# A change to a kernel

A Trainium2 kernel in Tile. Each change is traced through the code before it is run; then its result is given, and at the end why.

## The inputs

From the reference program:

~~~python
D_MODEL = 1024
BATCH = 1
SEQ = 1024
DEPTH = 2
GRID_W = 64
CTX_LEN = 256
EPS = 1e-6
N_MOD = 6
RET_HEADS = 4
RET_DK = 128
RET_DV = 128
RET_CHUNK = 128
ROPE_BASE = 10000.0
FNET_GROUPS = 4
FNET_CH = 128
DN_HEADS = 4
DN_DK = 128
DN_DV = 128
DN_CHUNK = 64
DN_CONV = 3
SGU_GROUPS = 4
SGU_CH = 128
SGU_CHUNK = 128
MOE_GROUPS = 4
MOE_EXP_PER_GROUP = 8
MOE_EXPERTS = MOE_GROUPS * MOE_EXP_PER_GROUP
MOE_TOP_K = 2
MOE_HIDDEN = 512
MOE_BLOCK = 128
RET_QK = RET_HEADS * RET_DK
RET_V = RET_HEADS * RET_DV
FNET_W = FNET_GROUPS * FNET_CH
E_K = RET_QK
E_V = 2 * RET_QK
E_G = 2 * RET_QK + RET_V
E_F = 2 * RET_QK + 2 * RET_V
EVEN_IN = E_F + FNET_W
EVEN_MIX = RET_V + FNET_W
DN_QK = DN_HEADS * DN_DK
DN_V = DN_HEADS * DN_DV
SGU_W = SGU_GROUPS * SGU_CH
O_K = DN_QK
O_V = 2 * DN_QK
O_Z = 2 * DN_QK + DN_V
O_A = O_Z + DN_V
O_U = O_A + 4 * DN_HEADS
O_S = O_U + SGU_W
ODD_IN = O_S + SGU_W
ODD_MIX = DN_V + SGU_W
kernel_name = 'hybrid_prefix_diffusion_block'
F32 = jnp.float32
~~~

The reference program's inputs, by name, type and shape:

~~~text
x: float32 [1, 1024, 1024]
c: float32 [1, 1024]
ctx: float32 [1, 256, 1024]
c_ctx: float32 [1024]
norm1_w: float32 [2, 1024]
norm2_w: float32 [2, 1024]
ada_w: float32 [2, 1024, 6144]
ada_b: float32 [2, 6144]
even_w_in: float32 [1, 1024, 2560]
ret_decay_logit: float32 [1, 2, 4]
ret_gn_w: float32 [1, 512]
even_w_out: float32 [1, 1024, 1024]
odd_w_in: float32 [1, 1024, 3088]
dn_conv_w: float32 [1, 3, 1536]
dn_a_log: float32 [1, 2, 4]
dn_dt_bias: float32 [1, 2, 4]
dn_norm_w: float32 [1, 128]
sgu_w: float32 [1, 4, 128, 128]
sgu_b: float32 [1, 4, 128]
odd_w_out: float32 [1, 1024, 1024]
router_g_w: float32 [2, 1024, 4]
router_g_b: float32 [2, 4]
router_e_w: float32 [2, 1024, 32]
router_e_b: float32 [2, 32]
moe_w_gate: float32 [2, 32, 1024, 512]
moe_w_up: float32 [2, 32, 1024, 512]
moe_w_down: float32 [2, 32, 512, 1024]
final_norm_w: float32 [1024]
~~~

## The kernel

This version passes the check below. Parts that the changes do not touch are left out, as marked.

~~~python
import math
from contextlib import ExitStack
import numpy as np
import concourse.bass as bass
import concourse.tile as tile
from concourse import mybir
F32 = mybir.dt.float32
F32R = mybir.dt.float32r
BF16 = mybir.dt.bfloat16
F16 = mybir.dt.float16
I32 = mybir.dt.int32
AF = mybir.ActivationFunctionType
OP = mybir.AluOpType
# ... lines 14 to 16 left out
P = 128
D = 1024
KD = D // P
NCTX = 256
NLAT = 1024
NTOK = NCTX + NLAT
# ... lines 23 to 29 stand in the diff
    inv = np.power(np.float32(10000.0), -(np.arange(32, dtype=np.float32)) / np.float32(32)).astype(np.float32)
    row = (t // 64).astype(np.float32)
    col = (t % 64).astype(np.float32)
    ang = np.concatenate([row[:, None] * inv, col[:, None] * inv], -1).astype(np.float32).astype(np.float64)
    cs, sn = np.cos(ang).T.astype(np.float32), np.sin(ang).T.astype(np.float32)
# ... lines 35 to 55 left out
    for l in range(7):
        b = 1 << l
        blk = (i[:, None] // (2 * b)) == (i[None, :] // (2 * b))
        odd = (i // b) % 2 == 1
        low = blk & odd[:, None] & ~odd[None, :]
        if l == 0:
            mk += [(np.eye(128) - low) / 4096, (np.eye(128) - low.T) / 4096]
        else:
            mk += [(np.eye(128) - low)[:, ~odd] / 4096, (np.eye(128) - low.T)[:, odd] / 4096]
    c["lvl"] = np.concatenate(mk, 1).astype(np.float32)
    c["far"] = np.concatenate([np.where(i[:, None] <= i[None, :], 0.0, -1e30), np.where(i[:, None] >= i[None, :], 0.0, -1e30)], 1).astype(np.float32)
    c["desc"] = np.tile((8.0 - np.arange(8))[None], (128, 1)).astype(np.float32)
    c["iota"] = np.tile(np.arange(128)[None], (128, 1)).astype(np.float32)
    tv = [list(range(10)), [n - 2 for n in ORDER1] + [0, 0]]
# ... lines 70 to 88 stand in the diff
    def rsqrt(self, pool, x, n, name, scale=1.0, eps=EPS):
        v = self.nc.vector
        xe = pool.tile([P, n], F32, name=name + "_x", tag=name + "_x")
        xh = pool.tile([P, n], F32, name=name + "_h", tag=name + "_h")
        y = pool.tile([P, n], F32, name=name + "_y", tag=name + "_y")
        s = pool.tile([P, n], F32, name=name + "_s", tag=name + "_s")
        si = pool.tile([P, n], I32, name=name + "_i", tag=name + "_i")
        v.tensor_scalar(out=xe, in0=x, scalar1=scale, scalar2=eps, op0=OP.mult, op1=OP.add)
        v.tensor_scalar(out=xh, in0=xe, scalar1=-0.5, scalar2=None, op0=OP.mult)
        v.tensor_scalar(out=si, in0=xe.bitcast(I32), scalar1=1, scalar2=None, op0=OP.logical_shift_right)
        v.tensor_scalar(out=y.bitcast(I32), in0=si, scalar1=-1.0, scalar2=float(0x5F3759DF), op0=OP.mult, op1=OP.add)
        for _ in range(3):
            v.tensor_tensor(out=s, in0=y, in1=y, op=OP.mult)
            v.tensor_tensor(out=s, in0=s, in1=xh, op=OP.mult)
            v.scalar_tensor_tensor(out=y, in0=s, scalar=1.5, in1=y, op0=OP.add, op1=OP.mult)
        return y
    def after(self, inst, other):
        self.tc.add_manual_dep(inst.ins, other.ins.name, mybir.DependencyInfo(mybir.DependencyClass.NoSync, mybir.DependencyReason.DATA), reason="order")
    def split(self, pool, raw, shape, name, after=None):
        hi = pool.tile(shape, F32R, name=name + "h", tag=name + "h")
        lo = pool.tile(shape, F32R, name=name + "l", tag=name + "l")
        a = self.nc.scalar.activation(hi, raw, AF.Copy)
        b = self.nc.vector.tensor_tensor(out=lo, in0=raw, in1=hi.bitcast(F32), op=OP.subtract)
        if after:
            self.after(a, after[0])
# ... lines 114 to 120 stand in the diff
    def run(self, upto=99):
        tc, nc = self.tc, self.nc
        with ExitStack() as st:
            self.cst = st.enter_context(tc.tile_pool(name="cst", bufs=1))
            self.dr = st.enter_context(tc.tile_pool(name="dr", bufs=1, space=DRAM))
            self.rt = st.enter_context(tc.tile_pool(name="rt", bufs=1))
            self.consts()
            self.ada_setup()
            self.xs = [self.t["ctx"][0, 0:128], self.t["ctx"][0, 128:256]] + [self.t["x"][0, i * 128:(i + 1) * 128] for i in range(8)]
            self.rawn = 2112
            self.tags = {"op": ("op", 2), "lg": ("lg", 1)}
            with tc.tile_pool(name="raw", bufs=4, reuse_waits="tile") as self.raw:
                self.layer0_a()
                if upto <= 1:
                    return
                self.layer0_b()
                if upto <= 2:
                    self.nc.sync.dma_start(self.dbg["x1"], self.x1_d)
                    self.nc.sync.dma_start(self.dbg["h2"], self.h2_d)
                    self.nc.sync.dma_start(self.dbg["lgt"], self.lgt)
                    return
                self.layer1_pre()
                self.moe(0, 0, self.layer1_ws)
            self.raw = self.wring
            self.layer1()
            self.moe(1, 2)
            self.wst.close()
    def consts(self):
        nc, t = self.nc, self.t
        self.ident = self.cst.tile([P, P], F32, name="ident")
        nc.sync.dma_start(self.ident, t["k_ident"])
        self.id16 = self.cst.tile([P, P], F16, name="id16")
        nc.vector.tensor_copy(self.id16, self.ident)
        self.one = self.cst.tile([P, 1], F32, name="one1")
        nc.vector.memset(self.one, 1.0)
        self.rq = self.cst.tile([P, 8, 4], F32, name="rq")
        self.rk1 = self.cst.tile([P, 10, 4], F32, name="rk1")
        self.idm = self.cst.tile([P, P], F16, name="idm")
# ... lines 159 to 177 left out
    def ada_steps(self, layer, blk, pool, ps):
        nc, t = self.nc, self.t
        box = {}
        def step(k):
            w = self.raw.tile([P, self.rawn], F32, name="raw", tag="raw")[:, 0:2048]
            nc.sync.dma_start(w, t["ada_w"][layer, k * P:(k + 1) * P, blk * 2048:(blk + 1) * 2048])
            if k == 0:
                acc = box["a"] = ps.tile([P, 512], F32, name="adaps", tag="ada", bufs=1)
# ... lines 186 to 190 left out
            acc = box["a"]
# ... lines 192 to 202 left out
            col = lambda a: a.rearrange("p (j q) -> p q j", q=4)
            S, A, nw = [(self.Sc, self.Ac, self.n1c), (self.S2c, None, None), (None, self.A2c, self.n2c)][blk]
# ... lines 205 to 215 left out
    def bcast(self, pool, src, name, bufs=None):
# ... lines 217 to 231 left out
            tp = ps.tile([P, 4, P], F32, name="tp", tag="tp", bufs=2)
# ... lines 233 to 239 left out
        nc.scalar.activation(junk, x, AF.Square, accum_out=ss)
# ... lines 241 to 260 left out
        raw = self.raw.tile([P, self.rawn], F32, name="raw", tag="raw")[:, 0:KD * n * P].rearrange("p (k c) -> p k c", k=KD)
# ... lines 262 to 267 left out
        self.qT_d = dr.tile([512, NTOK], F32, name="qT_d")
        self.kT_d = dr.tile([512, NTOK], F32, name="kT_d")
        self.v_d = dr.tile([NTOK, 512], F32, name="v_d")
# ... lines 271 to 297 left out
                    raw = self.raw.tile([P, self.rawn], F32, name="raw", tag="raw")[:, 0:2048].rearrange("p (k c) -> p k c", k=KD)
# ... lines 299 to 321 left out
                    acc = ps.tile([P, 512], F32, name="acc", tag="acc", bufs=4)
# ... lines 323 to 370 left out
            acc = ps.tile([P, 512], F32, name="acc", tag="acc", bufs=4)
# ... lines 372 to 392 left out
        if what in "qk" and b > 0:
# ... lines 394 to 406 left out
        ac = fp.tile([P, 2, 256], F32, name="fc", tag="fc", bufs=1)
# ... lines 408 to 417 left out
        A, S = OP.add, OP.subtract
# ... lines 419 to 436 left out
        G = fp.tile([P, 8, 256], F32, name="fx", tag="fx")
# ... lines 438 to 443 left out
        stt = v.scalar_tensor_tensor
        stt(out=G[:, 1], in0=Z[:, 5], scalar=c, in1=Z[:, 4], op0=OP.mult, op1=A)
        stt(out=G[:, 5], in0=Z[:, 5], scalar=-c, in1=Z[:, 4], op0=OP.mult, op1=A)
        stt(out=G[:, 3, re], in0=Z[:, 7, im], scalar=c, in1=Z[:, 6, re], op0=OP.mult, op1=A)
        stt(out=G[:, 3, im], in0=Z[:, 7, re], scalar=-c, in1=Z[:, 6, im], op0=OP.mult, op1=A)
        stt(out=G[:, 7, re], in0=Z[:, 7, im], scalar=-c, in1=Z[:, 6, re], op0=OP.mult, op1=A)
        stt(out=G[:, 7, im], in0=Z[:, 7, re], scalar=c, in1=Z[:, 6, im], op0=OP.mult, op1=A)
        def tokens():
            yT = fp.tile([P, 8, 256], F32, name="fx", tag="fx").rearrange("p a b -> p (a b)")[:, 0:NTOK]
            for q in range(3):
                n = 2 if q == 2 else 4
                p = ps.tile([P, 4, P], F32, name="fdf", tag="tp", bufs=2)
                for j in range(n):
                    src, tab, k1 = (gc, tokc, j) if q == 2 else (G, tok, 4 * q + j)
                    nc.tensor.matmul(p[:, j, :], lhsT=src[:, k1, re], rhs=tab[:, k1, 0, :], start=True, stop=False)
                    nc.tensor.matmul(p[:, j, :], lhsT=src[:, k1, im], rhs=tab[:, k1, 1, :], start=False, stop=True)
                if q == 2:
                    o = yT[:, 0:NCTX].rearrange("p (b a) -> p a b", a=2)
                else:
                    o = yT[:, NCTX:].rearrange("p (b a) -> p a b", a=8)[:, 4 * q:4 * q + 4, :]
                nc.scalar.activation(o, p[:, 0:n, :], AF.Copy)
            nc.gpsimd.dma_start(self.yT_d[g * P:(g + 1) * P, :], yT)
# ... lines 466 to 471 left out
        nc.scalar.activation(lg, lg, AF.Exp, scale=-1.0)
# ... lines 473 to 483 left out
        nc.scalar.activation(self.gch, lg, AF.Exp, scale=128.0)
        E = tmp.tile([P, 2, 4, P], F32, name="dtab2")
# ... lines 486 to 495 left out
    def ret_begin(self, ps):
# ... lines 497 to 500 left out
        with tc.tile_pool(name="dtp", bufs=1, side="right", reuse_waits="tile") as tmp:
            self.decay_tables(b0, tmp)
        wk = self.wk0 = self.b0.enter_context(tc.tile_pool(name="wk0", bufs=2, side="right", reuse_waits="tile"))
        order = [1, 0] + list(range(9, 1, -1))
# ... lines 505 to 516 left out
        kT = self.chunk_T(wk, self.kT_d, n, "kT")
        vv = self.flat(wk, self.v_d[n * P:(n + 1) * P, :], "vv")
# ... lines 519 to 521 left out
        tp = ps.tile([P, 4, P], F32, name="tp", tag="tp", bufs=2)
# ... lines 523 to 559 left out
    def load_wout(self, pool, W, scales, qs=(1, 0, 3, 2), at={}):
# ... lines 561 to 564 left out
            raw = self.raw.tile([P, self.rawn], F32, name="raw", tag="raw")[:, 0:2048].rearrange("p (k c) -> p k c", k=4)
# ... lines 566 to 594 left out
        kT, vv = self.load_kv(self.wk0, n)
        qT = self.chunk_T(self.wk0, self.qT_d, n, "qT")
# ... lines 597 to 601 left out
        for d, S in ((0, SF), (1, SB)):
# ... lines 603 to 627 left out
        tp = ps.tile([P, 4, P], F32, name="tp", tag="tp", bufs=2)
# ... lines 629 to 665 left out
        nc.scalar.activation(h2, x, AF.Square, accum_out=ss)
# ... lines 667 to 687 left out
            tp = ps.tile([P, 4, P], F32, name="tp", tag="tp", bufs=2)
# ... lines 689 to 695 left out
    def chunk_T(self, pool, src, n, tag, bufs=None):
# ... lines 697 to 699 left out
    def flat(self, pool, src, tag, bufs=None):
        r = pool.tile([P, 4, P], F32, name=tag, tag=tag, bufs=bufs)
        self.nc.sync.dma_start(r.rearrange("p h c -> p (h c)"), src)
        return r
    def route_begin(self, layer, t0):
        nc, t = self.nc, self.t
        rt = self.rt
        NT = 10 - t0
# ... lines 708 to 717 left out
    def route_part(self, ps, a, n, tag):
# ... lines 719 to 721 left out
        NT = self.lgt.shape[1]
        last = a + n == NT
        tl = slice(a, a + n)
        scr = self.raw.tile([P, self.rawn], F32, name="raw", tag="raw")
# ... lines 726 to 738 left out
        iota, tri, ones = sm(P), sm(P), sm(P)
# ... lines 740 to 803 left out
        d, sg, e2, w1 = sm(n, 4), sm(n), sm(n), sm(n)
# ... lines 805 to 821 left out
    def route_end(self, wk, xp, ps):
        nc = self.nc
        v = nc.vector
        NT = self.lgt.shape[1]
# ... lines 826 to 892 left out
    def moe(self, layer, t0, tail=None):
        tc, nc, t = self.tc, self.nc, self.t
        v = nc.vector
        NT = 10 - t0
# ... lines 897 to 900 left out
        with ExitStack() as st:
# ... lines 902 to 909 left out
            NX = 3
# ... lines 911 to 920 left out
                    w = self.raw.tile([P, self.rawn], F32, name="raw", tag="raw")[:, 0:2048]
# ... lines 922 to 984 left out
            def first(e):
# ... lines 986 to 989 left out
                acc = gate_up(rows_T(xe[e % NX]), w)
# ... lines 991 to 1010 left out
    def moe_rest(self, wk, xp, xe, load, halves, gather, scatter, rows_T, gate_up, act, act_T, down):
# ... lines 1012 to 1023 left out
        with ExitStack() as st:
# ... lines 1025 to 1029 left out
            jc, one, sel = xp.tile([P, 1], F32, name="jc"), xp.tile([P, 2], F32, name="lfo"), xp.tile([P, 2, 20], F32, name="sel")
# ... lines 1031 to 1041 left out
        self.wring = self.wst.enter_context(self.tc.tile_pool(name="wring", bufs=4, side="right", reuse_waits="tile"))
# ... lines 1043 to 1047 left out
            raw = self.raw.tile([P, 2112], F32, name="raw", tag="raw")
# ... lines 1049 to 1057 left out
    def layer1(self):
# ... lines 1059 to 1063 left out
        self.kT_d = dr.tile([512, NTOK], F32, name="kT1_d")
        self.qT_d = dr.tile([512, NTOK], F32, name="qT1_d")
# ... lines 1066 to 1069 left out
        self.v_d = dr.tile([NTOK, 512], F32, name="v1_d")
        self.kx_d = dr.tile([10, P, 1024], F32, name="kx_d")
        self.row_d = dr.tile([80, P], F32, name="row_d")
        self.E_d = dr.tile([20, P, 512], F32, name="E_d")
# ... lines 1074 to 1076 left out
        with ExitStack() as s1:
# ... lines 1078 to 1084 left out
            with ExitStack() as st:
                raw = pool(st, name="raw1", bufs=2)
                cp = pool(st, name="cp1", bufs=1)
                sg = pool(st, name="sg1", bufs=2)
                self.abt = cp.tile([P, 10, 16], F32, name="abt")
                self.smv = cp.tile([P, 8, 4, 2], F32, name="smv")
                with ExitStack() as s2:
                    wk = pool(s2, name="nx1", bufs=2)
                    for i in range(10):
# ... lines 1094 to 1097 left out
                        self.inproj_s(sg, ps, i, hT)
                self.inproj1(hT, raw, cp, sg, ps, pool, h0st, ckst, wo_at)
            b1 = pool(s1, name="c1", bufs=1)
            wk = pool(s1, name="cw", bufs=1)
            self.mid_setup(1, b1)
            self.wo.update(self.load_wout(None, t["odd_w_out"][0], self.wsc, (3, 2), wo_at))
            mm, hh = self.mm, {}
# ... lines 1105 to 1111 stand in the diff
                if i > 1:
                    self.router(1, wk, ps, i - 2, *hh.pop(i - 2))
# ... lines 1114 to 1116 left out
    def delta_chain(self, ck, ps):
        S = [ck.tile([P, 4, P], F32, name=f"S{d}", bufs=1) for d in range(2)]
        self.OF = {}
        o0, o1 = list(range(10)), [1, 0] + list(range(9, 1, -1))
        for j in range(10):
            self.steps = j
            gens = [self.dn_chunk(ck, ps, o[j], d, S[d], j) for d, o in enumerate((o0, o1))]
            while gens:
                gens = [g for g in gens if next(g, 0) is None]
                if gens:
                    yield
            self.steps = j + 1
            yield
# ... lines 1130 to 1146 left out
        nc.scalar.activation(xn, x, AF.Square, accum_out=ss)
        r = self.rsqrt(wk, ss, 1, "nr", scale=1.0 / D)
        nc.scalar.activation(xn, x, AF.Copy, scale=r)
        return xn
    def inproj_s(self, sg, ps, i, hT):
# ... lines 1152 to 1154 left out
        if i == 1:
            acc = ps.tile([P, 512], F32, name="acc", tag="acc", bufs=3)
            w = self.ws[1]
            for k in range(KD):
                self.mm3(acc[0:16, 0:256], w[0][:, k, 248:264], w[1][:, k, 248:264], hT[0][0][:, k, :], hT[0][1][:, k, :], k == 0, k == KD - 1)
            ac = sg.tile([16, 256], F32, name="ac", tag="e")
# ... lines 1161 to 1167 stand in the diff
        s = sg.tile([P, 512], F32, name="s", tag="e")
        for half, w in enumerate(self.ws):
            acc = ps.tile([P, 512], F32, name="acc", tag="acc", bufs=3)
            for k in range(KD):
                self.mm3(acc[:, 0:264], hT[b][0][:, k, o:o + P], hT[b][1][:, k, o:o + P], w[0][:, k, :], w[1][:, k, :], k == 0, k == KD - 1)
            n = 264 if half == 0 else 248
            nc.scalar.activation(s[:, half * 264:half * 264 + n], acc[:, 0:n], AF.Gelu)
            if half:
                v.tensor_copy(self.abt[:, i, :], acc[:, 248:264])
        nc.gpsimd.dma_start(self.s_d[i * P:(i + 1) * P, :], s)
        s6 = sg.tile([P, 4, 6], F32, name="s6", tag="s6")
        for g in range(4):
            v.bn_stats(out=s6[:, g, :], in_=s[:, g * P:(g + 1) * P])
            v.bn_aggr(out=self.smv[:, i - 2, g, :], in_=s6[:, g, :])
    def sgu(self, sg, ps, i, wsT, sb):
        nc = self.nc
        v = nc.vector
# ... lines 1185 to 1195 stand in the diff
        W = t["odd_w_in"][0]
        cw = cp.tile([P, 12, 3], F32, name="cw")
        for j in range(3):
            nc.sync.dma_start(cw[:, :, j], t["dn_conv_w"][0, j:j + 1, :].rearrange("a (b p) -> p (a b)", p=P))
        pst, gst = ExitStack(), ExitStack()
# ... lines 1201 to 1225 stand in the diff
                    r = raw.tile([P, KD, P], F32, name="raw1", tag="raw1")
                    nc.sync.dma_start(r, W[:, c0 + ch * P:c0 + ch * P + P].rearrange("(k p) c -> p k c", p=P))
                    w = self.wring.tile([P, 2112], F32R, name="wr", tag="raw")[:, 0:2048].rearrange("p (s k c) -> p s k c", s=2, k=KD)
                    nc.scalar.activation(w[:, 0], r, AF.Copy)
                    (nc.gpsimd if c0 in (1024, 0) else v).tensor_tensor(out=w[:, 1], in0=r, in1=w[:, 0].bitcast(F32), op=OP.subtract)
                    yield w
        it = pieces()
# ... lines 1233 to 1286 stand in the diff
        L = NCTX if b == 0 else NLAT
        if b < 2:
            self.xr = sg.tile([P, NLAT + 2], F32, name="xr", tag="xr")
            v.memset(self.xr[:, 0:1], 0.0)
            v.memset(self.xr[:, L + 1:L + 2], 0.0)
        xr = self.xr
        o = 1 + (512 if b == 2 else 0)
        nc.scalar.activation(xr[:, o:o + n], acc[:, 0:n], AF.Copy)
        if b == 1:
            return
        y = sg.tile([P, NLAT], F32, name="cy", tag="cy")[:, 0:L]
        c = conv + ch
        nc.scalar.activation(y, xr[:, 1:L + 1], AF.Copy, scale=cw[:, c, 1:2])
        v.scalar_tensor_tensor(out=y, in0=xr[:, 0:L], scalar=cw[:, c, 0:1], in1=y, op0=OP.mult, op1=OP.add)
        v.scalar_tensor_tensor(out=y, in0=xr[:, 2:L + 2], scalar=cw[:, c, 2:3], in1=y, op0=OP.mult, op1=OP.add)
# ... lines 1302 to 1330 stand in the diff
        al = gp.tile([P, 8], F32, name="al")
        dt = gp.tile([P, 8], F32, name="dtb")
        nc.sync.dma_start(al, t["dn_a_log"].rearrange("a d h -> a (d h)").to_broadcast([P, 8]))
        nc.sync.dma_start(dt, t["dn_dt_bias"].rearrange("a d h -> a (d h)").to_broadcast([P, 8]))
        tri = gp.tile([P, 3, P], F32, name="tri3")
        nc.sync.dma_start(tri[:, 0], t["k_tri_ui"])
        nc.sync.dma_start(tri[:, 1], t["k_tri_li"])
        v.memset(tri[:, 2], 1.0)
        self.far = gp.tile([P, 2, P], F32, name="far")
        nc.sync.dma_start(self.far, t["k_far"].rearrange("p (d c) -> p d c", d=2))
        def T(name, pool=gp):
            return pool.tile([P, 10, 8], F32, name=name)
        x, u, gl = T("gx_"), T("gu_"), T("gl_")
        self.beta, self.G, self.eg, self.et, self.el, self.neg = [T(n, rt) for n in ("dbeta", "dG", "deg", "det", "del", "dneg")]
# ... lines 1345 to 1349 left out
        nc.scalar.activation(u, u, AF.Exp, scale=-1.0)
        nc.scalar.activation(self.beta, self.abt[:, :, 8:16], AF.Exp, scale=-1.0)
        nc.scalar.activation(u, u, AF.Ln, bias=1.0)
        v.tensor_scalar(out=x, in0=x, scalar1=0.0, scalar2=None, op0=OP.max)
        v.tensor_tensor(out=x, in0=x, in1=u, op=OP.add)
# ... lines 1355 to 1375 stand in the diff
        src = self.row_d[n * 8:n * 8 + 8, :].rearrange("(a r) c -> a (r c)", a=1)
        nc.sync.dma_start(g.rearrange("p h c -> p (h c)"), src.to_broadcast([P, 1024]))
        for c in range(8):
            nc.vector.scalar_tensor_tensor(out=g[:, c, :], in0=g[:, c, :], scalar=self.G[:, n, c:c + 1], in1=self.far[:, c // 4, :], op0=OP.subtract, op1=OP.min)
        nc.scalar.activation(g, g, AF.Exp)
        nc.gpsimd.dma_start(self.E_d[2 * n:2 * n + 2].rearrange("d p c -> p d c"), g.rearrange("p (d h) c -> p d (h c)", d=2))
# ... lines 1382 to 1384 left out
    def dn_prep_begin(self, pp, sg):
# ... lines 1386 to 1392 left out
        self.pm = {}
        for l in range(1, 7):
            for d in range(2):
                p = self.pm[l, d] = pp.tile([P, 4, P], F16, name=f"pm{l}{d}")
                self.nc.vector.tensor_copy(p, self.id16[:, None, :].to_broadcast([P, 4, P]))
    def dn_prep(self, pp, ps, n):
        nc = self.nc
        v = nc.vector
# ... lines 1401 to 1436 stand in the diff
            pq = ps.tile([P, 2, 4, 64], F32, name="pq", tag="c0")
            blk = lambda a: a.rearrange("p h (n b) -> p h n b", b=1 << l)
# ... lines 1439 to 1454 stand in the diff
        Rh, Rl, Wd = {}, {}, {}
# ... lines 1456 to 1464 stand in the diff
        yield
# ... lines 1466 to 1483 stand in the diff
        stt = v.scalar_tensor_tensor
        lat = n >= 2
        b4 = lambda a: a[:, :, None].to_broadcast([P, 4, P])
        ds_ = slice(4 * d, 4 * d + 4)
        col = lambda a, h: a[:, n, 4 * d + h:4 * d + h + 1]
        kx = wk.tile([P, 2, 4, P], F32, name="kx", tag="kx")
        nc.sync.dma_start(kx.rearrange("p s h c -> p (s h c)"), self.kx_d[n])
        vv = self.flat(wk, self.v_d[n * P:(n + 1) * P, :], "vv")
        U = self.flat(wk, self.U_d[2 * n + d], "U")
        if lat:
            qT = self.chunk_T(wk, self.qT_d, n, "qT")
            E = self.flat(wk, self.E_d[2 * n + d], "E")
# ... lines 1496 to 1502 stand in the diff
            nc.gpsimd.tensor_tensor(out=kx[:, 1], in0=kx[:, 1], in1=b4(self.et[:, n, ds_]), op=OP.mult)
# ... lines 1504 to 1525 stand in the diff
                for h in range(4):
                    stt(out=S[:, h, :], in0=S[:, h, :], scalar=col(self.el, h), in1=p[:, h, :], op0=OP.mult, op1=OP.add)
# ... lines 1528 to 1543 stand in the diff
        m = n - 2
        b4 = lambda a: a[:, :, None].to_broadcast([P, 4, P])
        o = self.OF[n]
        zT = self.chunk_T(wk, self.zT_d, n, "zT")
        uT = self.chunk_T(wk, self.uT_d, n, "uT")
        gs = self.chunk_T(wk, self.gsT_d, n, "gs")
        nc.gpsimd.tensor_tensor(out=uT, in0=uT, in1=gs, op=OP.mult)
        ss, rho = [wk.tile([P, 4], F32, name=x, tag=x) for x in ("oss", "rho")]
        sq = wk.tile([P, 4, P], F32, name="sq", tag="sm", bufs=2)
        nc.scalar.activation(sq, o, AF.Square)
        v.tensor_reduce(out=ss, in_=sq, op=OP.add, axis=AX.X)
        sc = float(np.float32(128.0) ** np.float32(-0.5))
        v.tensor_scalar(out=rho, in0=self.rq[:, m, :], scalar1=sc, scalar2=None, op0=OP.mult)
        v.tensor_tensor(out=ss, in0=ss, in1=rho, op=OP.mult)
        v.tensor_tensor(out=ss, in0=ss, in1=rho, op=OP.mult)
        r = self.rsqrt(wk, ss, 4, "qr", scale=1.0 / 128)
        v.tensor_tensor(out=rho, in0=rho, in1=r, op=OP.mult)
# ... lines 1561 to 1567 stand in the diff
        nc, t = self.nc, self.t
        self.fx = []
        for i in range(4):
            x = tile().rearrange("p (a d) -> p a d", a=2)
            for j in range(2):
                r0 = (2 * i + j + 2) * P
                nc.sync.dma_start(x[:, j], self.x1_d[r0:r0 + P, :])
                self.fx.append(x[:, j])
# ... lines 1576 to 1583 left out
            y = self.raw.tile([P, self.rawn], F32, name="raw", tag="raw")[:, 0:2048].rearrange("p (a d) -> p a d", a=2)
# ... lines 1585 to 1614 left out
~~~

## The check

Each version is built for the chip and then run in the instruction-level simulator with its race detector on. The run must end, and the outputs must be finite and agree with the reference within bounds. A version can fail by a data race, a semaphore race, a deadlock, NaN or inf, wrong values, a read of memory that it has not written, or a refusal by the build. The simulator fills memory that was never written with NaN and refuses most reads of bytes that still belong to an earlier tile. Tile gives a tile its slot at its first write; tiles of one tag take their slots in the order in which the code first writes them, while other ready work may be reordered; a deadlock over slots is found when the kernel is built.

## Change 1, to the kernel above

~~~diff
--- before.py
+++ after.py
@@ -23,7 +23,7 @@
 EPS = 1e-6
 BLKS = [(0, 256), (256, 512), (768, 512)]
 ORDER1 = [5, 6, 4, 7, 3, 8, 2, 9]
-PREP, CHAIN = 3, 2
+CHAIN0, CHAIN, LAG = 1, 3, {"k": 8, "v": 5, "q": 5}
 def host_consts():
     c = {}
     t = np.arange(NLAT)
@@ -70,19 +70,21 @@
     c["tokv"] = np.concatenate([2.0 * (np.array(x)[None] * 128 + i[:, None]) + 1 for x in tv], 1).astype(np.float32)
     return c
 CONSTS = host_consts()
-class Lane:
-    def __init__(self, gens, n):
-        self.wait, self.live, self.n = list(gens), [], n
-    def run(self, times):
-        for _ in range(times):
-            while self.wait and len(self.live) < self.n:
-                self.live.append(self.wait.pop(0))
-            if not self.live:
-                return
-            self.live = [g for g in self.live if (g() if callable(g) else next(g, 0) is None)]
+class InOrder:
+    def __init__(self, emit):
+        self.emit, self.last = emit, None
+    def __getattr__(self, name):
+        def call(*a, **k):
+            r = getattr(self.emit.nc.tensor, name)(*a, **k)
+            if self.last is not None:
+                self.emit.after(r, self.last)
+            self.last = r
+            return r
+        return call
 class Emit:
     def __init__(self, tc, t, out, dbg=None):
         self.tc, self.nc, self.t, self.out = tc, tc.nc, t, out
+        self.pe = self.nc.tensor
         self.dbg = dbg or {}
     def copy_act(self, out, in_, scale=1.0):
         self.nc.scalar.activation(out, in_, AF.Copy, scale=scale)
@@ -114,7 +116,7 @@
             self.after(b, after[1])
         return hi, lo
     def mm3(self, ps, lh, ll, rh, rl, start, stop):
-        m = self.nc.tensor.matmul
+        m = self.pe.matmul
         m(ps, lhsT=lh, rhs=rh, start=start, stop=False)
         m(ps, lhsT=lh, rhs=rl, start=False, stop=False)
         m(ps, lhsT=ll, rhs=rh, start=False, stop=stop)
@@ -1105,7 +1107,7 @@
             for i in range(10):
                 if 0 < i < 8:
                     while self.steps < 7 + i // 2:
-                        self.chain.run(1)
+                        next(self.chain)
                     mm[i] = self.dn_out(self.co, ps, ORDER1[i])
                 if 0 < i < 9:
                     hh[i - 1] = self.outproj(1, wk, ps, ORDER1[i - 1], *mm.pop(i - 1), self.wo)
@@ -1161,7 +1163,7 @@
             nc.scalar.activation(ac, acc[0:16, 0:256], AF.Copy)
             tp = ps.tile([P, 2, 16], F32, name="tp", tag="tp", bufs=2)
             for j in range(2):
-                nc.tensor.transpose(tp[:, j, :], ac[:, j * P:(j + 1) * P], self.ident[0:16, 0:16])
+                self.pe.transpose(tp[:, j, :], ac[:, j * P:(j + 1) * P], self.ident[0:16, 0:16])
             v.tensor_copy(self.abt[:, 0:2, :], tp)
         if i < 2:
             return
@@ -1185,11 +1187,14 @@
         s = self.flat(sg, self.s_d[i * P:(i + 1) * P, :], "e")
         for g in range(4):
             nc.gpsimd.tensor_scalar(out=s[:, g, :], in0=s[:, g, :], scalar1=self.smv[:, i - 2, g, 0:1], scalar2=self.smv[:, i - 2, g, 1:2], op0=OP.subtract, op1=OP.mult)
+        yield
+        yield
         tp = ps.tile([P, 4, P], F32, name="tp", tag="tp", bufs=2)
         for g in range(4):
-            nc.tensor.matmul(tp[:, g, :], lhsT=s[:, g, :], rhs=wsT[:, g, :], start=True, stop=True)
+            self.pe.matmul(tp[:, g, :], lhsT=s[:, g, :], rhs=wsT[:, g, :], start=True, stop=True)
         v.tensor_tensor(out=s, in0=tp, in1=sb, op=OP.add)
         nc.gpsimd.dma_start(self.gsT_d.rearrange("(g p) t -> p g t", p=P)[:, :, i * P:(i + 1) * P], s)
+        yield
     def inproj1(self, hT, raw, cp, sg, ps, pool, h0st, ckst, wo_at):
         tc, nc, t = self.tc, self.nc, self.t
         v = nc.vector
@@ -1201,25 +1206,50 @@
         nw = self.cst.tile([P, 1], F32, name="dnw")
         nc.sync.dma_start(nw, t["dn_norm_w"].rearrange("a p -> p a"))
         self.wo, self.wsc = {}, [nw] * 4 + [None] * 4
-        gp = pool(gst, name="gp", bufs=1)
+        gp = self.sp = pool(gst, name="gp", bufs=1)
         dp = pool(gst, name="dp", bufs=3)
         wsT = cp.tile([P, 4, P], F32, name="wsT")
-        wsr = sg.tile([P, 4, P], F32, name="e", tag="e")
-        nc.sync.dma_start(wsr, t["sgu_w"][0].rearrange("g p q -> p g q"))
-        tp = ps.tile([P, 4, P], F32, name="tp", tag="tp", bufs=2)
-        for g in range(4):
-            nc.tensor.transpose(tp[:, g, :], wsr[:, g, :], self.ident)
-        nc.scalar.activation(wsT, tp, AF.Copy)
         sb = cp.tile([P, 4, P], F32, name="sb")
         nc.sync.dma_start(sb, t["sgu_b"].rearrange("a g p -> a (g p)").to_broadcast([P, 512]).rearrange("q (g p) -> q g p", g=4))
-        self.dn_gates(cp, gp, ps)
-        self.sp = gp
-        var = gp.tile([P, 32], F32, name="var")
-        v.tensor_copy(var.rearrange("p (i g) -> p i g", g=4), self.smv[:, :, :, 1])
-        r = self.rsqrt(gp, var, 32, "sr")
-        v.tensor_copy(self.smv[:, :, :, 1], r.rearrange("p (i g) -> p i g", g=4))
         order = (0, 1, 9, 2, 8, 3, 7, 4, 6, 5)
-        decay = Lane([lambda n=n: self.dn_decay(dp, n) for n in order], 1)
+        self.pe = InOrder(self)
+        self.now, due, live = 0, [], []
+        def later(n, f):
+            due.append((self.now + n, f))
+        def start(g, every=1):
+            live.append((g, every, self.now))
+        def beat():
+            self.now += 1
+            for x in [x for x in due if x[0] <= self.now]:
+                due.remove(x)
+                x[1]()
+            for x in list(live):
+                if (self.now - x[2]) % x[1] == 0 and next(x[0], 0) == 0:
+                    live.remove(x)
+        def gates():
+            yield from self.gate_weights(sg, ps, wsT)
+            yield from self.dn_gates(gp, ps)
+            var = gp.tile([P, 32], F32, name="var")
+            v.tensor_copy(var.rearrange("p (i g) -> p i g", g=4), self.smv[:, :, :, 1])
+            r = self.rsqrt(gp, var, 32, "sr")
+            v.tensor_copy(self.smv[:, :, :, 1], r.rearrange("p (i g) -> p i g", g=4))
+            for n in order:
+                self.dn_decay(dp, n)
+                yield
+                yield
+                yield
+        def preps():
+            g = [self.dn_prep(pp, ps, n) for n in order]
+            k = 0
+            while g:
+                for x in [x for i, x in enumerate(g[:2]) if k >= 11 * (i + 10 - len(g))]:
+                    if next(x, 0) == 0:
+                        g.remove(x)
+                k += 1
+                yield
+        def sgus():
+            for n in range(2, 10):
+                yield from self.sgu(sg, ps, n, wsT, sb)
         def pieces():
             for c0 in (512, 1024, 0, 1536, 2064):
                 for ch in range(4):
@@ -1233,54 +1263,52 @@
         w = {}
         names = [(what, ch) for what in "kvqzu" for ch in range(4)]
         units = [(s, b) for s in range(18) for b in range(3) if b or s < 8] + [(s, b) for b in (1, 2) for s in (18, 19)]
-        prep = None
+        start(gates())
         for s, b in units:
-            if s not in w:
-                w[s] = next(it)
+            while len(w) < min(s + 2, 20):
+                w[len(w)] = next(it)
             what, ch = names[s]
             conv = {"k": 4, "v": 8, "q": 0}.get(what)
             if (what, ch, b) == ("v", 0, 0):
+                while live:
+                    beat()
                 gst.close()
-                pp = pool(pst, name="pp1", bufs=1)
+                pp = self.sp = pool(pst, name="pp1", bufs=1)
                 self.dn_prep_begin(pp, sg)
-                self.sp = pp
-                prep = Lane([self.dn_prep(pp, ps, n) for n in order], 2)
-                sgu = Lane([lambda n=n: self.sgu(sg, ps, n, wsT, sb) for n in range(2, 10)], 1)
+                prep = preps()
+                start(prep)
+                start(sgus(), 4)
             if (what, ch, b) == ("q", 0, 1):
                 h0st.close()
                 ck = pool(ckst, name="ck", bufs=2, side="right")
-                self.chain = Lane([self.delta_chain(ck, ps)], 1)
-            if (what, ch, b) == ("z", 0, 1):
-                prep.run(999)
+                self.chain = self.delta_chain(ck, ps)
+            if (what, ch, b) == ("z", CHAIN0, 1):
+                for _ in prep:
+                    pass
                 pst.close()
                 self.ofp = pool(ckst, name="of", bufs=1, side="right")
                 self.co = pool(ckst, name="co", bufs=1, side="right")
+                start(self.chain, CHAIN)
             t0, n = BLKS[b]
             acc = ps.tile([P, 512], F32, name="acc", tag="acc", bufs=3)
             for k in range(KD):
                 self.mm3(acc[:, 0:n], w[s][:, 0, k, :], w[s][:, 1, k, :], hT[b][0][:, k, :], hT[b][1][:, k, :], k == 0, k == KD - 1)
+                if k in ((2, 5, 7) if b == 0 else (1, 2, 3, 5, 6, 7)):
+                    beat()
             if conv is None:
                 e = sg.tile([P, 512], F32, name="e", tag="e")
                 nc.scalar.activation(e, acc, AF.Silu if what == "z" else AF.Gelu)
                 nc.gpsimd.dma_start((self.zT_d if what == "z" else self.uT_d)[ch * P:(ch + 1) * P, t0:t0 + n], e)
             else:
-                self.conv1(sg, ps, what, ch, b, n, conv, cw, acc)
-            if what == "k":
-                decay.run(1)
-            elif what in "vq":
-                prep.run(PREP)
-                if b == 1:
-                    sgu.run(1)
-                if what == "q" and ch > 0 and b:
-                    self.chain.run(1)
-                    assert self.steps < 2 or b == 2
-            else:
-                self.chain.run(CHAIN)
+                f = self.conv1(sg, ps, what, ch, b, n, conv, cw, acc)
+                if f:
+                    later(LAG[what], f)
             if s == 19:
                 self.wo.update(self.load_wout(None, t["odd_w_out"][0], self.wsc, [(1,), (0,)][b - 1], wo_at))
             if s == 18 and b == 2:
-                sgu.run(999)
                 self.mm = {0: self.dn_out(self.co, ps, ORDER1[0])}
+        assert not due
+        self.pe = nc.tensor
     def conv1(self, sg, ps, what, ch, b, n, conv, cw, acc):
         nc = self.nc
         v = nc.vector
@@ -1302,29 +1330,43 @@
         nc.scalar.activation(y, y, AF.Silu)
         g0 = 0 if b == 0 else NCTX
         if what == "v":
-            for j in range(0, L // P, 4):
-                m = min(4, L // P - j)
-                tp = ps.tile([P, 4, P], F32, name="tp", tag="tp", bufs=2)
-                for q in range(m):
-                    nc.tensor.transpose(tp[:, q, :], y[:, (j + q) * P:(j + q + 1) * P], self.ident)
-                e = sg.tile([P, 4, P], F32, name="e", tag="e")
-                nc.scalar.activation(e[:, 0:m], tp[:, 0:m], AF.Copy)
-                t0 = g0 + j * P
-                nc.gpsimd.dma_start(self.v_d[t0:t0 + m * P, ch * P:(ch + 1) * P].rearrange("(m p) c -> p m c", p=P), e[:, 0:m])
-        else:
-            nc.gpsimd.dma_start((self.kT_d if what == "k" else self.qT_d)[ch * P:(ch + 1) * P, g0:g0 + L], y)
-        if what != "v":
-            nc.scalar.activation(xr[:, 0:L], y, AF.Square)
+            def tokens():
+                for j in range(0, L // P, 4):
+                    m = min(4, L // P - j)
+                    tp = ps.tile([P, 4, P], F32, name="tp", tag="tp", bufs=2)
+                    for q in range(m):
+                        self.pe.transpose(tp[:, q, :], y[:, (j + q) * P:(j + q + 1) * P], self.ident)
+                    e = sg.tile([P, 4, P], F32, name="e", tag="e")
+                    nc.scalar.activation(e[:, 0:m], tp[:, 0:m], AF.Copy)
+                    t0 = g0 + j * P
+                    nc.gpsimd.dma_start(self.v_d[t0:t0 + m * P, ch * P:(ch + 1) * P].rearrange("(m p) c -> p m c", p=P), e[:, 0:m])
+            return tokens
+        nc.gpsimd.dma_start((self.kT_d if what == "k" else self.qT_d)[ch * P:(ch + 1) * P, g0:g0 + L], y)
+        nc.scalar.activation(xr[:, 0:L], y, AF.Square)
+        def sums():
             p = ps.tile([P, 8], F32, name="qn", tag="tp", bufs=2)
             for m in range(L // P):
-                nc.tensor.matmul(p[:, m:m + 1], lhsT=xr[:, m * P:(m + 1) * P], rhs=self.one, start=True, stop=True)
-            sums = self.rq if what == "q" else self.rk1
+                self.pe.matmul(p[:, m:m + 1], lhsT=xr[:, m * P:(m + 1) * P], rhs=self.one, start=True, stop=True)
+            s = self.rq if what == "q" else self.rk1
             n0 = 0 if what == "q" else g0 // P
-            v.tensor_copy(sums[:, n0:n0 + L // P, ch], p[:, 0:L // P])
-            if ch == 3 and b == 2:
-                f = sums.rearrange("p m h -> p (m h)")
-                v.tensor_copy(f, self.rsqrt(self.sp, f, f.shape[1], "qr"))
-    def dn_gates(self, cp, gp, ps):
+            v.tensor_copy(s[:, n0:n0 + L // P, ch], p[:, 0:L // P])
+            if ch == 3:
+                f = s[:, n0:n0 + L // P].rearrange("p m h -> p (m h)")
+                v.tensor_copy(f, self.rsqrt(self.sp, f, L // 32, f"qr{b}"))
+        return sums
+    def gate_weights(self, sg, ps, wsT):
+        nc = self.nc
+        wsr = sg.tile([P, 4, P], F32, name="e", tag="e")
+        nc.sync.dma_start(wsr, self.t["sgu_w"][0].rearrange("g p q -> p g q"))
+        yield
+        yield
+        yield
+        yield
+        tp = ps.tile([P, 4, P], F32, name="tp", tag="tp", bufs=2)
+        for g in range(4):
+            self.pe.transpose(tp[:, g, :], wsr[:, g, :], self.ident)
+        nc.scalar.activation(wsT, tp, AF.Copy)
+    def dn_gates(self, gp, ps):
         nc, t = self.nc, self.t
         v = nc.vector
         rt = self.rt
@@ -1355,21 +1397,26 @@
         v.tensor_tensor(out=gl, in0=x, in1=bc(al), op=OP.mult)
         v.tensor_scalar(out=self.beta, in0=self.beta, scalar1=1.0, scalar2=None, op0=OP.add)
         v.reciprocal(self.beta, self.beta)
+        for _ in range(6):
+            yield
         g = ps.tile([P, 2, 10, 8], F32, name="gps", tag="tp", bufs=2)
         for d in range(2):
-            nc.tensor.matmul(g[:, 0, :, 4 * d:4 * d + 4], lhsT=tri[:, d], rhs=gl[:, :, 4 * d:4 * d + 4], start=True, stop=True)
-        nc.tensor.matmul(g[:, 1], lhsT=tri[:, 2], rhs=gl, start=True, stop=True)
+            self.pe.matmul(g[:, 0, :, 4 * d:4 * d + 4], lhsT=tri[:, d], rhs=gl[:, :, 4 * d:4 * d + 4], start=True, stop=True)
+        self.pe.matmul(g[:, 1], lhsT=tri[:, 2], rhs=gl, start=True, stop=True)
         v.tensor_copy(self.G, g[:, 0])
         nc.scalar.activation(self.eg, g[:, 0], AF.Exp)
         nc.scalar.activation(self.el, g[:, 1], AF.Exp)
         v.tensor_tensor(out=x, in0=g[:, 1], in1=self.G, op=OP.subtract)
         nc.scalar.activation(self.et, x, AF.Exp)
         v.tensor_scalar(out=self.neg, in0=self.eg, scalar1=-1.0, scalar2=None, op0=OP.mult)
+        yield
+        yield
         tp = ps.tile([80, P], F32, name="gtp", tag="tp", bufs=2)
-        nc.tensor.transpose(tp, self.G.rearrange("p a b -> p (a b)"), self.ident)
+        self.pe.transpose(tp, self.G.rearrange("p a b -> p (a b)"), self.ident)
         rw = gp.tile([80, P], F32, name="rw_")
         v.tensor_copy(rw, tp)
         nc.gpsimd.dma_start(self.row_d, rw)
+        yield
     def dn_decay(self, dp, n):
         nc = self.nc
         g = dp.tile([P, 8, P], F32, name="dec", tag="dec")
@@ -1401,36 +1448,41 @@
         b4 = lambda a: a[:, :, None].to_broadcast([P, 4, P])
         m4 = lambda a, w=P: a[:, None, :].to_broadcast([P, 4, w])
         kT = self.chunk_T(pp, self.kT_d, n, "kT1")
+        AT = {}
+        for d in range(2):
+            AT[d] = self.flat(pp, self.E_d[2 * n + d], "E1", bufs=2)
+            nc.gpsimd.tensor_tensor(out=AT[d], in0=AT[d], in1=b4(self.beta[:, n, 4 * d:4 * d + 4]), op=OP.mult)
+        yield
+        yield
         tp = ps.tile([P, 4, P], F32, name="tp", tag="tp", bufs=2)
         for h in range(4):
-            nc.tensor.transpose(tp[:, h, :], kT[:, h, :], self.ident)
+            self.pe.transpose(tp[:, h, :], kT[:, h, :], self.ident)
         kx = pp.tile([P, 2, 4, P], F32, name="kx1", tag="kx1")
         v.tensor_tensor(out=kx[:, 1], in0=tp, in1=b4(self.rk1[:, n]), op=OP.mult)
         yield
         tp = ps.tile([P, 4, P], F32, name="tp", tag="tp", bufs=2)
         for h in range(4):
-            nc.tensor.transpose(tp[:, h, :], kx[:, 1, h, :], self.ident)
+            self.pe.transpose(tp[:, h, :], kx[:, 1, h, :], self.ident)
         nc.scalar.activation(kx[:, 0], tp, AF.Copy)
         nc.gpsimd.dma_start(self.kx_d[n], kx.rearrange("p s h c -> p (s h c)"))
+        yield
         kk = ps.tile([P, 4, P], F32, name="kk", tag="tp", bufs=2)
         for h in range(4):
-            nc.tensor.matmul(kk[:, h, :], lhsT=kx[:, 0, h, :], rhs=kx[:, 0, h, :], start=True, stop=True)
-        yield
+            self.pe.matmul(kk[:, h, :], lhsT=kx[:, 0, h, :], rhs=kx[:, 0, h, :], start=True, stop=True)
         A, Al, T, U = {}, {}, {}, {}
         for d in range(2):
-            AT = self.flat(pp, self.E_d[2 * n + d], "E1", bufs=2)
-            nc.gpsimd.tensor_tensor(out=AT, in0=AT, in1=b4(self.beta[:, n, 4 * d:4 * d + 4]), op=OP.mult)
             A[d], Al[d], T[d], U[d] = [pp.tile([P, 4, P], F16, name=f"{x}16{d}", tag=f"{x}16{d}", bufs=2) for x in ("A", "L", "T", "U")]
-            v.tensor_tensor(out=AT, in0=kk, in1=AT, op=OP.mult)
-            nc.gpsimd.affine_select(out=AT, in_=AT, pattern=[[0, 4], [1, P]], base=0, channel_multiplier=-1, compare_op=OP.not_equal, fill=1.0)
-            nc.scalar.activation(A[d], AT, AF.Copy, scale=4096.0)
-            v.scalar_tensor_tensor(out=Al[d], in0=AT, scalar=4096.0, in1=A[d], op0=OP.mult, op1=OP.subtract)
+            v.tensor_tensor(out=AT[d], in0=kk, in1=AT[d], op=OP.mult)
+            nc.gpsimd.affine_select(out=AT[d], in_=AT[d], pattern=[[0, 4], [1, P]], base=0, channel_multiplier=-1, compare_op=OP.not_equal, fill=1.0)
+            nc.scalar.activation(A[d], AT[d], AF.Copy, scale=4096.0)
+            v.scalar_tensor_tensor(out=Al[d], in0=AT[d], scalar=4096.0, in1=A[d], op0=OP.mult, op1=OP.subtract)
             v.tensor_tensor(out=U[d], in0=A[d], in1=m4(self.lv0[:, 1 - d, :]), op=OP.mult)
+        yield
         yield
         for d in range(2):
             tq = ps.tile([P, 4, P], F16, name="tq", tag=("c1", "o")[d])
             for h in range(4):
-                nc.tensor.transpose(tq[:, h, :], U[d][:, h, :], self.id16)
+                self.pe.transpose(tq[:, h, :], U[d][:, h, :], self.id16)
             nc.scalar.activation(T[d], tq, AF.Copy)
         for l in range(1, 7):
             yield
@@ -1439,16 +1491,17 @@
             for d in range(2):
                 Tc = self.half(T[d], l, d)
                 for h in range(4):
-                    nc.tensor.matmul(blk(pq[:, d])[:, h], lhsT=A[d][:, h, :], rhs=Tc[:, h], start=True, stop=True)
+                    self.pe.matmul(blk(pq[:, d])[:, h], lhsT=A[d][:, h, :], rhs=Tc[:, h], start=True, stop=True)
                 v.tensor_tensor(out=self.half(self.pm[l, d], l, d), in0=blk(pq[:, d]), in1=blk(m4(self.lvc[:, l - 1, d, :], 64)), op=OP.mult)
+            yield
             for d in range(2):
                 tu = ps.tile([P, 2, 4, 64], F32, name="tu", tag=("c1", "o")[d])
                 pm = self.pm[l, d]
                 pc, Uc = self.half(pm, l, d), self.half(U[d], l, 1 - d)
                 for h in range(4):
-                    nc.tensor.matmul(blk(tu[:, 0])[:, h], lhsT=U[d][:, h, :], rhs=pc[:, h], start=True, stop=True)
+                    self.pe.matmul(blk(tu[:, 0])[:, h], lhsT=U[d][:, h, :], rhs=pc[:, h], start=True, stop=True)
                 for h in range(4):
-                    nc.tensor.matmul(blk(tu[:, 1])[:, h], lhsT=pm[:, h, :], rhs=Uc[:, h], start=True, stop=True)
+                    self.pe.matmul(blk(tu[:, 1])[:, h], lhsT=pm[:, h, :], rhs=Uc[:, h], start=True, stop=True)
                 nc.scalar.activation(self.half(T[d], l, d), blk(tu[:, 0]), AF.Copy)
                 nc.scalar.activation(Uc, blk(tu[:, 1]), AF.Copy)
         yield
@@ -1456,9 +1509,9 @@
         for d in range(2):
             p = ps.tile([P, 4, P], F32, name="rs", tag=("c1", "o")[d])
             for h in range(4):
-                nc.tensor.matmul(p[:, h, :], lhsT=A[d][:, h, :], rhs=T[d][:, h, :], start=True, stop=False)
-                nc.tensor.matmul(p[:, h, :], lhsT=Al[d][:, h, :], rhs=T[d][:, h, :], start=False, stop=False)
-                nc.tensor.matmul(p[:, h, :], lhsT=self.idm, rhs=self.id16, start=False, stop=True)
+                self.pe.matmul(p[:, h, :], lhsT=A[d][:, h, :], rhs=T[d][:, h, :], start=True, stop=False)
+                self.pe.matmul(p[:, h, :], lhsT=Al[d][:, h, :], rhs=T[d][:, h, :], start=False, stop=False)
+                self.pe.matmul(p[:, h, :], lhsT=self.idm, rhs=self.id16, start=False, stop=True)
             Rh[d], Rl[d], Wd[d] = A[d], Al[d], T[d]
             nc.scalar.activation(Rh[d], p, AF.Copy, scale=-1.0)
             v.scalar_tensor_tensor(out=Rl[d], in0=p, scalar=-1.0, in1=Rh[d], op0=OP.mult, op1=OP.subtract)
@@ -1466,18 +1519,19 @@
         for d in range(2):
             p = ps.tile([P, 4, P], F32, name="rw", tag=("c1", "o")[d])
             for h in range(4):
-                nc.tensor.matmul(p[:, h, :], lhsT=Rh[d][:, h, :], rhs=U[d][:, h, :], start=True, stop=True)
+                self.pe.matmul(p[:, h, :], lhsT=Rh[d][:, h, :], rhs=U[d][:, h, :], start=True, stop=True)
             nc.scalar.activation(Wd[d], p, AF.Copy, scale=1.0 / 4096)
         yield
         for d in range(2):
             p = ps.tile([P, 4, P], F32, name="ru", tag=("c1", "o")[d])
             for h in range(4):
-                nc.tensor.matmul(p[:, h, :], lhsT=Rh[d][:, h, :], rhs=U[d][:, h, :], start=True, stop=False)
-                nc.tensor.matmul(p[:, h, :], lhsT=Rl[d][:, h, :], rhs=U[d][:, h, :], start=False, stop=False)
-                nc.tensor.matmul(p[:, h, :], lhsT=Rh[d][:, h, :], rhs=Wd[d][:, h, :], start=False, stop=True)
+                self.pe.matmul(p[:, h, :], lhsT=Rh[d][:, h, :], rhs=U[d][:, h, :], start=True, stop=False)
+                self.pe.matmul(p[:, h, :], lhsT=Rl[d][:, h, :], rhs=U[d][:, h, :], start=False, stop=False)
+                self.pe.matmul(p[:, h, :], lhsT=Rh[d][:, h, :], rhs=Wd[d][:, h, :], start=False, stop=True)
             R = pp.tile([P, 4, P], F32, name="R32", tag="R32")
             v.scalar_tensor_tensor(out=R, in0=p, scalar=1.0 / 4096, in1=U[d], op0=OP.mult, op1=OP.add)
             nc.gpsimd.dma_start(self.U_d[2 * n + d], R.rearrange("p h c -> p (h c)"))
+        yield
     def dn_chunk(self, wk, ps, n, d, S, j):
         nc = self.nc
         v = nc.vector
@@ -1496,7 +1550,7 @@
         if j > 0:
             p = ps.tile([P, 4, P], F32, name="ks", tag=f"c{d}")
             for h in range(4):
-                nc.tensor.matmul(p[:, h, :], lhsT=kx[:, 0, h, :], rhs=S[:, h, :], start=True, stop=True)
+                self.pe.matmul(p[:, h, :], lhsT=kx[:, 0, h, :], rhs=S[:, h, :], start=True, stop=True)
             for h in range(4):
                 stt(out=vv[:, h, :], in0=p[:, h, :], scalar=col(self.neg, h), in1=vv[:, h, :], op0=OP.mult, op1=OP.add)
         if j < 9:
@@ -1504,22 +1558,29 @@
         yield
         p = ps.tile([P, 4, P], F32, name="tr", tag=f"c{d}")
         for h in range(4):
-            nc.tensor.matmul(p[:, h, :], lhsT=U[:, h, :], rhs=vv[:, h, :], start=True, stop=True)
+            self.pe.matmul(p[:, h, :], lhsT=U[:, h, :], rhs=vv[:, h, :], start=True, stop=True)
         vn = U
         v.tensor_tensor(out=vn, in0=p, in1=b4(self.beta[:, n, ds_]), op=OP.mult)
         if lat:
             kq = ps.tile([P, 4, P], F32, name="kq", tag="tp", bufs=2)
             for h in range(4):
-                nc.tensor.matmul(kq[:, h, :], lhsT=kx[:, 0, h, :], rhs=qT[:, h, :], start=True, stop=True)
+                self.pe.matmul(kq[:, h, :], lhsT=kx[:, 0, h, :], rhs=qT[:, h, :], start=True, stop=True)
             v.tensor_tensor(out=E, in0=kq, in1=E, op=OP.mult)
-            qs = ps.tile([P, 4, P], F32, name="qs", tag="o")
+            qs = ps.tile([P, 4, P], F32, name="qs", tag=("o", "acc")[d], bufs=(1, 3)[d])
             for h in range(4):
-                nc.tensor.matmul(qs[:, h, :], lhsT=qT[:, h, :], rhs=S[:, h, :], start=True, stop=True)
+                self.pe.matmul(qs[:, h, :], lhsT=qT[:, h, :], rhs=S[:, h, :], start=True, stop=True)
+            if n not in self.OF:
+                OF = self.OF[n] = self.ofp.tile([P, 4, P], F32, name=f"OF{n}")
+                v.tensor_tensor(out=OF, in0=qs, in1=b4(self.eg[:, n, ds_]), op=OP.mult)
+            else:
+                OF = self.OF[n]
+                for h in range(4):
+                    stt(out=OF[:, h, :], in0=qs[:, h, :], scalar=col(self.eg, h), in1=OF[:, h, :], op0=OP.mult, op1=OP.add)
         yield
         if j < 9:
             p = ps.tile([P, 4, P], F32, name="su", tag=f"c{d}")
             for h in range(4):
-                nc.tensor.matmul(p[:, h, :], lhsT=kx[:, 1, h, :], rhs=vn[:, h, :], start=True, stop=True)
+                self.pe.matmul(p[:, h, :], lhsT=kx[:, 1, h, :], rhs=vn[:, h, :], start=True, stop=True)
             if j == 0:
                 v.tensor_copy(S, p)
             else:
@@ -1528,16 +1589,8 @@
         if lat:
             o = ps.tile([P, 4, P], F32, name="av", tag="acc", bufs=3)
             for h in range(4):
-                nc.tensor.matmul(o[:, h, :], lhsT=E[:, h, :], rhs=vn[:, h, :], start=True, stop=True)
-            first = n not in self.OF
-            if first:
-                self.OF[n] = self.ofp.tile([P, 4, P], F32, name=f"OF{n}")
-                nc.scalar.activation(self.OF[n], o, AF.Copy)
-            OF = self.OF[n]
-            for h in range(4):
-                stt(out=OF[:, h, :], in0=qs[:, h, :], scalar=col(self.eg, h), in1=OF[:, h, :], op0=OP.mult, op1=OP.add)
-            if not first:
-                v.tensor_tensor(out=OF, in0=o, in1=OF, op=OP.add)
+                self.pe.matmul(o[:, h, :], lhsT=E[:, h, :], rhs=vn[:, h, :], start=True, stop=True)
+            v.tensor_tensor(out=OF, in0=o, in1=OF, op=OP.add)
     def dn_out(self, wk, ps, n):
         nc = self.nc
         v = nc.vector
@@ -1561,7 +1614,7 @@
         v.tensor_tensor(out=o, in0=o, in1=b4(rho), op=OP.mult)
         tp = ps.tile([P, 4, P], F32, name="tp", tag="tp", bufs=2)
         for h in range(4):
-            nc.tensor.transpose(tp[:, h, :], o[:, h, :], self.ident)
+            self.pe.transpose(tp[:, h, :], o[:, h, :], self.ident)
         v.tensor_tensor(out=zT, in0=tp, in1=zT, op=OP.mult)
         return self.mix_split(wk, zT, uT)
     def final_pre(self, tile):
~~~

### Trace

1. The hunks in order.
- Constants: `PREP` goes; `CHAIN0` and `LAG` arrive, and `CHAIN` goes from 2 to 3.
- `Lane` becomes `InOrder`, which adds a no-sync edge from each PE call to the previous one; `mm3` and the layer-1 matmuls go through `self.pe`.
- `layer1`: `next(self.chain)` replaces the Lane run.
- `sgu` becomes a generator that holds its "e" tile over two yields.
- `inproj1`: beats inside the k loop, queues `due` and `live`, weights fetched one piece ahead.
- `conv1`: the PE part is returned as a delayed closure; rsqrt is done per block.
- `gate_weights` and `dn_gates` are generators.
- `dn_prep`: AT for both d is loaded early, with more yields.
- `dn_chunk`: qs of d=1 moves to tag "acc", and OF starts from qs.
- `dn_out`: `self.pe`.

2. Beat numbers. A b=0 unit has 3 beats, b=1 and b=2 have 6 each. Pieces k and v (s 0-7) take 15 beats per channel, the rest 12. So k ends at now=60, v at 120, q at 168, and the unit (z,1,1) begins at 180.

3. Gates finished before `gst.close()`? `gate_weights` yields 4 times, `dn_gates` 6+2+1=9, decay 10×3=30, total 43; the generator ends at beat 44. At 60 `while live: beat()` finds nothing live, and the dp and gp work has been emitted, all of E_d included.

4. Is rk1 normalised before prep reads it? k channel 3, b=0 ends at 48, due 56: `f = s[:, 0:2]` is 8 wide and `L // 32` = 8. It runs with sp=gp, still open. k channel 3, b=2 ends at 60, due 68, with sp already pp; the width is 8×4=32=1024//32. Prep starts at 60: chunk 0 reads `self.rk1[:, n]` in its third segment, beat 63, columns done at 56. Chunk 1 starts at k=11 and also needs only b=0. Chunk 9 cannot start before k=22, beat 83, after 68. The old single rsqrt over 40 columns would have been too late; splitting it per block closes this.

5. xr has two slots; can the lag of 8 lock it? Within a k channel counted from 0: b=0 conv at 3 takes a tile with sums due 11; b=1 conv at 9 takes another, and the previous channel's b=2 tile (conv at 0) is due at 8. So the holder's last reader is emitted one beat earlier. Into v: k's last sums at beat 68, v's b=1 conv at 69. Tight, but ordered. In q the tile is due at 17 and the next is taken at 18.

6. cy for v: b=2 conv at 15, due 20; the next channel's b=0 y at 18 takes the slot freed by the tile due at 8; the next b=2 y at 30 follows the reads at 20. Two slots suffice.

7. Tag "e" with an open sgu tile. sgus advance every 4 beats, each s being open 8 beats: 64-72, 76-84, and so on. Tokens at 80 take two e tiles while s of 76-84 is open. Tile gives slots from a free pool, so the second takes the first one's slot after its DMA. Only a strict rotation would wait on the later s matmul. The eighth sgu stores at 156, before z writes e tiles at 174 on. wsr is the only e tile taken in its window of k.

8. InOrder against PSUM slots. Between these generators a lock needs a tile left open over a yield or a beat while another taker of its tag is emitted. tp: `sums`, `tokens`, `gate_weights`, the gates g, and prep's tp and kk are all read before their yield; kk now lies wholly in one segment. c0, c1, o: pq, tu, rs, rw, ru and ks, tr, su are read in their segments. acc: one unit tile is open during beats; qs of d=1 and av are consumed at once in the two remaining slots. The counts acc 3, tp 2, c0, c1, o make 8 banks, so the default must be 1, and `bufs=(1, 3)[d]` agrees with both tags.

9. Interleaving PE work between the accumulating mm3 calls: could another start clear acc's bits? The Trainium skill on PSUM says that the clear covers only the output's own bank and quadrants; acc has its own bank.

10. Prep interleave. A prep has about 22 yields; the partner starts 11 or 12 steps later. `self.pm[l, d]` is shared: written in one segment and read in the next. At two steps per level the partner is five or more levels away, so no overwrite falls between. E1 holds both d from segment 1 to 5, and kT1 and kx1 end by then, before the partner's first segment at 11. A16, L16, T16, U16 have two slots for two live preps. The last prep starts near k=103 and ends near 125; at now=180 about 120 steps are done, and `for _ in prep` emits the rest before `pst.close()`.

11. Is `self.sp` ever a closed pool? q channel 3's sums fall at 173, before 180, with pp open. Afterwards only z and u run, which queue nothing, so `assert not due` holds.

12. Chain. Three nexts per j, every third beat from (13,1). Through (18,2) there are 13 units, 78 beats, 26 nexts: j 0-7 are complete, steps=8. `dn_out(5)` needs d0 at j=5 and d1 at j=6, so 7 suffice. Its uT columns 640-768 belong to b=1, and (19,1) precedes (18,2). zT and gsT are written. Later `next(self.chain)` stops at steps 10 without StopIteration. prep, exhausted outside, returns 0 and leaves `live`.

13. OF values. For lat, d0 visits n=j and d1 n=11-j, never equal at one j. The first visitor writes qs·eg then adds o; the second accumulates both. The sum is unchanged. Each op has one PSUM input. S is read by qs before its step-3 update. `ofp` exists at the chain's first run.

14. Weights. wring has 4 slots: w[18] and w[19] live, plus `load_wout`'s raw, at most one per call. raw1 has two slots, each read at once. Tag widths in gp and pp barely change; pp stands beside ck as before.

15. Undecided by print: lines in `dn_gates` that might use the dropped `cp`, any other use of `Lane`, and whether `transpose` returns an object with `.ins`. `after` already works on such returns from scalar and vector calls. No printed line contradicts the change.

16. Weighing: the riskiest accesses are the xr slot reuse one beat after the sums (step 5) and rk1 before prep (step 4). `if x[0] <= self.now` with lag 8 closes the first, and the per-block rsqrt at 56 and 68 the second. No certain fault was found. The remaining risk is slot behaviour of tag "e" under forced PE order. The forecast is a pass.

Verdict before the run: it passes the check (chance of passing: 80 in 100).

### Result

The version passed the check.

## Why change 1 passed

A near version deadlocked:

~~~text
DeadlockException: Deadlock detected!
Tile E_18972 (needed by I-18973, InstDMACopy from kernel.py::704) is waiting for a slot of tag 'E' (without tag= or offset=, a tile's tag is its name) of pool 'ck' (bufs=2); all of that tag's slots are held by E_18813, E_18833.
Tile rho_20065 (needed by I-20069, InstTensorScalarPtr from kernel.py::1610) is waiting for a slot of tag 'rho' (without tag= or offset=, a tile's tag is its name) of pool 'co' (bufs=1); all of that tag's slots are held by rho_19858.
[cut]
~~~

From that version to this one:

~~~diff
--- before.py
+++ after.py
@@ -1351,7 +1351,7 @@
             n0 = 0 if what == "q" else g0 // P
             v.tensor_copy(s[:, n0:n0 + L // P, ch], p[:, 0:L // P])
-            if ch == 3 and b == 2:
-                f = s.rearrange("p m h -> p (m h)")
-                v.tensor_copy(f, self.rsqrt(self.sp, f, f.shape[1], "qr"))
+            if ch == 3:
+                f = s[:, n0:n0 + L // P].rearrange("p m h -> p (m h)")
+                v.tensor_copy(f, self.rsqrt(self.sp, f, L // 32, f"qr{b}"))
         return sums
     def gate_weights(self, sg, ps, wsT):
@@ -1567,7 +1567,14 @@
                 self.pe.matmul(kq[:, h, :], lhsT=kx[:, 0, h, :], rhs=qT[:, h, :], start=True, stop=True)
             v.tensor_tensor(out=E, in0=kq, in1=E, op=OP.mult)
-            qs = ps.tile([P, 4, P], F32, name="qs", tag="o")
+            qs = ps.tile([P, 4, P], F32, name="qs", tag=("o", "acc")[d], bufs=(1, 3)[d])
             for h in range(4):
                 self.pe.matmul(qs[:, h, :], lhsT=qT[:, h, :], rhs=S[:, h, :], start=True, stop=True)
+            if n not in self.OF:
+                OF = self.OF[n] = self.ofp.tile([P, 4, P], F32, name=f"OF{n}")
+                v.tensor_tensor(out=OF, in0=qs, in1=b4(self.eg[:, n, ds_]), op=OP.mult)
+            else:
+                OF = self.OF[n]
+                for h in range(4):
+                    stt(out=OF[:, h, :], in0=qs[:, h, :], scalar=col(self.eg, h), in1=OF[:, h, :], op0=OP.mult, op1=OP.add)
         yield
         if j < 9:
@@ -1584,13 +1591,5 @@
             for h in range(4):
                 self.pe.matmul(o[:, h, :], lhsT=E[:, h, :], rhs=vn[:, h, :], start=True, stop=True)
-            first = n not in self.OF
-            if first:
-                self.OF[n] = self.ofp.tile([P, 4, P], F32, name=f"OF{n}")
-                nc.scalar.activation(self.OF[n], o, AF.Copy)
-            OF = self.OF[n]
-            for h in range(4):
-                stt(out=OF[:, h, :], in0=qs[:, h, :], scalar=col(self.eg, h), in1=OF[:, h, :], op0=OP.mult, op1=OP.add)
-            if not first:
-                v.tensor_tensor(out=OF, in0=o, in1=OF, op=OP.add)
+            v.tensor_tensor(out=OF, in0=o, in1=OF, op=OP.add)
     def dn_out(self, wk, ps, n):
         nc = self.nc
~~~

The easiest place to break is `qs` in `dn_chunk` under `InOrder`, which ties each matmul to the one before. The near version puts both directions' `qs` in tag "o" and reads them only after the `yield`. At j=2, the first step with `lat` for both (n=2 and n=9), d0's `qs` holds "o". Its reader is the `stt` into OF, which follows `nc.scalar.activation(self.OF[n], o, AF.Copy)` and so needs d0's `av` matmul. `InOrder` puts that after d1's `qs` matmul, which waits for "o" (one slot, as `bufs=(1, 3)[d]` indicates): a cycle.

The message, as far as it is printed, does not name "o". Its `E` and `rho` waits are likely downstream: `E` is released by `av`, and `rho` belongs to `dn_out`, which reads OF.

This version reads each `qs` in the segment that writes it, by `v.tensor_tensor(out=OF, in0=qs, ...)` or the `stt`, and moves d1 to "acc". `av` then only adds to OF.

In the old kernel the same late read was safe: no edge tied the matmuls, so `av` of d0 could be scheduled before d1's `qs`. The rule comes from the code plus the stated slot rule.

On a chip. No chip run of this version is shown, and a pass in the simulator leaves that open.

The trace in hindsight. The forecast was right. Step 8 decided it with the right test, a tile left open over a yield while its tag is taken again, but it listed only `qs` of d=1; the d=0 `qs` in "o" was not listed, and the old late read was not contrasted. Step 16 ranked xr and rk1 above it. Recounted: beats 60, 120, 168, 180; 22 prep yields; 26 chain nexts.

Step 4's old rsqrt would have come at beat 68, after prep's read at 63: a second fault of the near version, not run there and absent here.

The pass settles step 15's doubts and the "e" slots of step 7. Step 8's default of one slot and step 14's `load_wout` rested on left-out lines.

To carry over. When matmuls are newly chained in program order, check for each single-slot PSUM tile that its last reader does not depend on a matmul emitted after the next writer of that tag.
